# A change to a kernel

A Trainium2 kernel in raw Bass. Each change is traced through the code before it is run; then its result is given, and at the end why.

## The inputs

From the reference program:

~~~python
D_MODEL = 1024
BATCH = 1
SEQ = 512
DEPTH = 2
GRID_W = 64
CTX_LEN = 256
EPS = 1e-6
NEG = -1e30
Q_BLOCK = 128
ROPE_DIM = 64
ROPE_THETA = 10000.0
A_HEADS = 8
A_KV_HEADS = 2
A_HEAD_DIM = ROPE_DIM
A_WINDOW = 128
B_HEADS = 4
B_HEAD_DIM = ROPE_DIM
C_HEADS = 4
C_Q_RANK = 256
C_KV_RANK = 128
C_NOPE_DIM = 128
C_ROPE_DIM = ROPE_DIM
C_V_DIM = 128
D_HEADS = 8
D_HEAD_DIM = 64
D_WIN_ROWS = 8
D_WIN_COLS = 16
MIX_EVEN = A_HEADS * A_HEAD_DIM + B_HEADS * 2 * B_HEAD_DIM
MIX_ODD = C_HEADS * C_V_DIM + D_HEADS * D_HEAD_DIM
EVEN_SPLITS = (A_HEADS * A_HEAD_DIM, A_KV_HEADS * A_HEAD_DIM, A_KV_HEADS * A_HEAD_DIM, B_HEADS * 2 * B_HEAD_DIM, B_HEADS * 2 * B_HEAD_DIM, B_HEADS * 2 * B_HEAD_DIM, MIX_EVEN)
ODD_SPLITS = (C_Q_RANK, C_KV_RANK, C_ROPE_DIM, D_HEADS * D_HEAD_DIM, D_HEADS * D_HEAD_DIM, D_HEADS * D_HEAD_DIM, MIX_ODD)
IN_EVEN = sum(EVEN_SPLITS)
IN_ODD = sum(ODD_SPLITS)
HEAD_DIM = 64
LRU_WIDTH = 512
LRU_BLOCKS = 8
LRU_BLOCK = LRU_WIDTH // LRU_BLOCKS
def setup_inputs(seed=0):
    out = dict(first_inputs(seed))
    for name, value in second_inputs(seed + 1).items():
        if name != "x":
            out[name + "_2"] = value
    return out
def setup_inputs(seed=0):
    import zlib
    import numpy as np
    out = dict(_drawn_inputs(seed))
    spreads = {}
    factors = {'ev_norm_g': 6.452,
     'ev_b_ada': 2.707,
     'ev_a_sink': 8.0,
     'ev_b_lambda': 8.0,
     'ev_b_subln_g': 7.434,
     'od_norm_g': 8.0,
     'od_b_ada': 4.064,
     'od_c_q_norm_g': 8.0,
     'od_c_kv_norm_g': 8.0,
     'od_d_rpb': 8.0,
     'l0_norm_mix_2': 3.319,
     'l0_norm_ffn_2': 4.245,
     'l0_mod_b_2': 3.597,
     'l0_conv_b_2': 8.0,
     'l0_lru_ba_2': 8.0,
     'l0_lru_bx_2': 8.0,
     'l0_cmp_pe_k_2': 8.0,
     'l0_cmp_w1_k_2': 4.308,
     'l0_cmp_w2_k_2': 4.307,
     'l1_norm_mix_2': 5.349,
     'l1_norm_ffn_2': 4.345,
     'l1_mod_b_2': 5.687}
    for name, (base, spread) in spreads.items():
        noise = np.random.default_rng([zlib.crc32(name.encode()), seed]).standard_normal(out[name].shape)
        drawn = base * np.exp(spread * noise) if base else spread * noise
        out[name] = jnp.asarray(drawn.astype(out[name].dtype))
    for name, factor in factors.items():
        out[name] = (out[name] * factor).astype(out[name].dtype)
    return out
~~~

## The kernel

This version passes the check below. Parts that the changes do not touch are left out, as marked.

~~~python
from contextlib import ExitStack
import numpy as np
import concourse.bass as bass
from concourse import mybir
F32 = mybir.dt.float32
F32R = mybir.dt.float32r
ALU = mybir.AluOpType
ACT = mybir.ActivationFunctionType
AXX = mybir.AxisListType.X
NEG = -1e30
LOW = -3e38
EPS = 1e-6
# ... lines 13 to 20 left out
    at = 0
# ... lines 22 to 29 left out
C_ID, C_ONE, C_COS, C_SIN, C_MA, C_CMP, C_DM, C_ROT, C_VALID = 0, 128, 256, 768, 1280, 1920, 2044, 2108, 2236
# ... lines 31 to 35 left out
        self.at = {}
class Stream:
    def __init__(self, eng):
        self.eng = eng
        self.met = {}
        self.last = None
    def wait_ge(self, signal, event):
        if self.eng is None:
            return
        value = event if isinstance(event, int) else signal.at[event]
        if self.met.get(id(signal), 0) < value:
            self.met[id(signal)] = value
            self.eng.wait_ge(signal.sem, value)
    def then_inc(self, signal, event=None, by=1):
        signal.n += by
        if event is not None:
            signal.at[event] = signal.n
        if self.eng is not None:
            self.last.then_inc(signal.sem, by)
        return signal.n
    def matmul(self, out, lhsT, rhs, start, stop):
        if self.eng is not None:
            self.last = self.eng.matmul(out, lhsT, rhs, start=start, stop=stop, skip_group_check=True)
        return self
# ... lines 60 to 63 left out
    def activation(self, out, in_, func, bias=0.0, scale=1.0, accum=None):
        if self.eng is not None and accum is None:
            self.last = self.eng.activation(out, in_, func, bias=bias, scale=scale)
        elif self.eng is not None:
            self.last = self.eng.activation(out, in_, func, bias=bias, scale=scale, accum_out=accum)
        return self
    def tensor_tensor(self, out, a, b, op):
        if self.eng is not None:
            self.last = self.eng.tensor_tensor(out, a, b, op)
        return self
    def tensor_scalar(self, out, a, s1, s2, op0, op1=None):
        if self.eng is not None and op1 is None:
            self.last = self.eng.tensor_scalar(out, a, s1, None, op0)
        elif self.eng is not None:
            self.last = self.eng.tensor_scalar(out, a, s1, s2, op0, op1)
        return self
# ... lines 80 to 83 left out
    def tensor_copy(self, out, a):
        if self.eng is not None:
            self.last = self.eng.tensor_copy(out, a)
        return self
    def memset(self, out, value):
        if self.eng is not None:
            self.last = self.eng.memset(out, value)
        return self
    def reciprocal(self, out, a):
# ... lines 93 to 100 stand in the diff
        if self.eng is not None:
            self.last = self.eng.tensor_tensor_reduce(out, a, b, scale, init, op0, op1, accum)
        return self
# ... lines 104 to 135 left out
PLAN = _ring_plan()
# ... lines 137 to 147 left out
STAGES = {"ev": ("ev_ada", 0, ("c", "cc"), "ev_g"), "od": ("od_ada", 0, ("c", "cc"), "od_g"),
# ... lines 149 to 151 left out
    loads, steps, after = [], [], {}
    i = 0
    for st, (w, c0, cds, g) in STAGES.items():
# ... lines 155 to 185 left out
def program(nc, A, out_d):
    ctx = ExitStack()
    with ctx:
        def sb(name, n):
            return ctx.enter_context(nc.sbuf_tensor(name, [128, n], F32))
# ... lines 191 to 201 left out
        WK, WKr = sb2("WK", 7680)
        ACC = sb("ACC", 1024)
        GATE = sb("GATE", 2048)
# ... lines 205 to 211 stand in the diff
        act_value, act_exp = signal("act_value"), signal("act_exp")
        dve_value, dve_mod, dve_max, dve_probs = (
            signal(n) for n in ("dve_value", "dve_mod", "dve_max", "dve_probs"))
        pool_value = signal("pool_value")
# ... lines 216 to 229 left out
        where = {}
# ... lines 231 to 250 left out
        maskA = CN[:, C_MA:C_MA + 640]
        rotT = CN[:, C_ROT:C_ROT + 128]
        sk = small(8)
# ... lines 254 to 265 left out
        sink8 = small(8)
# ... lines 267 to 277 left out
        def Ht(k, a=0, b=768):
            return H[:, k * 768 + a:k * 768 + b]
        def wide(st):
            return st in ("ev", "od")
        def Hh(st, k, a=0, b=512):
            s = 768 if wide(st) else 512
            return Hr[:, k * s + a:k * s + b]
        def Hl(st, k, a=0, b=512, h=Hr, x=Xr, g=GBr, w=WKr):
            if wide(st):
                return g[:, 10752 + k * 768 + a:10752 + k * 768 + b] if k < 7 else w[:, 6144 + a:6144 + b]
            if k < 4:
                return h[:, 4096 + k * 512 + a:4096 + k * 512 + b]
            return x[:, 2048 + k * 512 + a:2048 + k * 512 + b]
# ... lines 291 to 296 left out
        def bank(i, a=0, b=512):
            return PS[:, i * 512 + a:i * 512 + b]
        def half(ap, h):
            return ap[64 * h:64 * h + 64, :]
# ... lines 301 to 334 left out
        def rest_on_pool(i):
            name, j, _ = PLAN[i]
# ... lines 337 to 339 left out
        def pairs_of(Q, K, c_pieces):
            return dict(q=[Q(0), Q(1)], halves=[0, 1],
                        heads=[[(col, w, [(None, K(k0, w))]) for col, k0, w in c_pieces] for h in range(2)])
        def seated(units, tag):
            for u, U in enumerate(units):
                alt, nh = (u + 1) % 2, len(U["heads"])
# ... lines 346 to 348 left out
                groups = []
# ... lines 350 to 356 left out
                for key in ("c0", "sink", "gate", "valid", "diff", "done"):
                    U.setdefault(key, 0 if key == "c0" else None)
            return units
        def P_at(u, h, a, b):
# ... lines 361 to 368 stand in the diff
            for t in range(4):
                for n in range(4):
# ... lines 371 to 374 left out
                    c0, c1 = (128 if n == 0 else 0), (640 if n < 3 else 512)
                    pv = []
                    for h in range(2):
                        for col, k0, w in pieces:
                            for z in range(w // 128):
                                v = va + (k0 // 128 + z) * 128 + h * 64
                                pv.append((h, col - c0 + z * 128, 128, Bg(v, v + 64),
                                           half(bank(6, n * 128, n * 128 + 128), h)))
# ... lines 383 to 389 stand in the diff
                           half(bank(7, n * 128, n * 128 + 128), h)) for h in range(2) for z in range(2)]
# ... lines 391 to 397 stand in the diff
        kb = lambda t, a, b: Bg(3072 + t * 768 + a, 3072 + t * 768 + b)
        vb = 6144
        def units_b():
            units = []
            for t in range(4):
                for s0, nq, ob, kl in ((0, 4, 6, [(0, 0, 512), (512, 512, 256)]), (512, 2, 7, [(0, 512, 256)])):
                    nk = sum(w for _, _, w in kl)
                    for n in range(nq):
                        pv = [(0, col + z * 128, 128,
                               Bg(vb + (k0 // 128 + z) * 512 + t * 128, vb + (k0 // 128 + z) * 512 + (t + 1) * 128),
                               bank(ob, n * 128, n * 128 + 128)) for col, k0, w in kl for z in range(w // 128)]
# ... lines 409 to 415 stand in the diff
        ckv = lambda k, a, b: WK[:, 3072 + a:3072 + b]
        sqw = lambda k, a, b: WK[:, 3840 + k * 768 + a:3840 + k * 768 + b]
# ... lines 418 to 422 left out
        def units_m():
            units = []
            for h in range(4):
                ob = 6 + h % 2
                for n in range(4):
                    heads = [[(k0, w, [(qn(h, n * 128, n * 128 + 128), kn(h, k0, k0 + w)), (None, kr(k0, k0 + w))])
                              for k0, w in ((0, 512), (512, 256))]]
                    pv = [(0, z * 128, 128, Bg(vm + z * 512 + h * 128, vm + z * 512 + (h + 1) * 128),
                           bank(ob, n * 128, n * 128 + 128)) for z in range(6)]
                    units.append(dict(heads=heads, halves=[h % 2],
                                      q=[half(qr(h // 2, n * 128, n * 128 + 128), h % 2)],
                                      nk=768, masks=[None], scale=192.0 ** -0.5, pv=pv, ob=ob, first=True, last=True,
                                      done=(h, 0, 512) if n == 3 else None))
# ... lines 436 to 444 left out
        def units_n():
            units = []
# ... lines 447 to 469 left out
        def units_s():
            units = []
            for t in range(4):
                ob = 6 + t % 2
                for n in range(4):
                    nk = (n + 1) * 128
                    for br in range(3):
# ... lines 477 to 493 left out
                        units.append(dict(**heads, nk=31 if br == 0 else nk, masks=[m, m], scale=0.125, pv=pv,
                                          gate=Bg(g0, g0 + 2), valid=(br == 0 and n == 0), first=br == 0,
                                          last=br == 2, ob=ob,
                                          done=(4 + t, 0, 512) if (n == 3 and br == 2) else None))
            return seated(units, "S")
        kk = lambda a, b: Bg(a, b)
        ki = lambda a, b: Bg(512 + a, 512 + b)
        qi = lambda t, a, b: Bg(1024 + t * 512 + a, 1024 + t * 512 + b)
# ... lines 502 to 507 left out
        def units_d():
            units = []
            for t in range(8):
                ob = 6 + t % 2
                for n in range(4):
                    nk = (n + 1) * 128
                    m = [(0, nk, maskA[:, 512:640] if n == 0 else MB(n))]
                    pv = [(h, z * 128, 128, Bg(v1 + z * 128 + h * 64, v1 + z * 128 + h * 64 + 64),
                           half(bank(ob, n * 128, n * 128 + 128), h)) for h in range(2) for z in range(n + 1)]
                    units.append(dict(**pairs_of(lambda h, t=t, n=n: half(q1(t, n * 128, n * 128 + 128), h),
                                                 lambda k0, w: kk(k0, k0 + w), [(0, 0, nk)]),
                                      nk=nk, masks=[m, m], scale=0.125, pv=pv, first=True, last=True, ob=ob,
                                      done=(t, 0, 512) if n == 3 else None))
            return seated(units, "D")
        UNITS = {"A": units_a(), "B": units_b(), "M": units_m(), "N": units_n(), "S": units_s(), "D": units_d()}
# ... lines 523 to 527 left out
            return WKr[:, 4608 + z % 2 * 1024:5120 + z % 2 * 1024]
# ... lines 529 to 534 stand in the diff
        def diff_steps(i):
# ... lines 536 to 541 stand in the diff
                if what == "kc":
                    return kc2[j][:, t * 512:(t + 1) * 512]
                at = (vb if what == "vb" else vd) + t * 512 + j * 256
                return Bg(at, at + 256)
            if tag in ("va", "vm", "v0"):
                at, w = {"va": (va, 128), "vm": (vm, 512), "v0": (v0, 256)}[tag]
                return Bg(at + t * w, at + (t + 1) * w)
            if tag in ("ka", "kr", "kk", "ki"):
                return {"ka": ka, "kr": kr, "kk": kk, "ki": ki}[tag](s0, s0 + n)
            if tag == "ax":
                return axp(t, 3, 515)
            if tag in ("ga", "gm", "ag"):
                return Gt(t, s0, s0 + n)
            return {"qa": qa, "qb": qb, "kb": kb, "cq": cq, "ckv": ckv, "qn": qn, "qr": qr, "kn": kn, "qd": qd,
                    "kd": kd, "q0": q0, "ks": ks, "qi": qi, "q1": q1}[tag](t, s0, s0 + n)
        def product(tag, t, s0, n):
            return bank(where["p", tag, t, s0], 0, n)
        def tensor(pe):
# ... lines 560 to 562 left out
            def next_bank(event, by):
                turn["at"] += 1
                b = turn["set"][turn["at"] % len(turn["set"])]
                take_bank(b, by)
                where[event] = b
                return b
# ... lines 569 to 618 left out
            def fm_split(st, i, m, tag, t, by, segs=LOC, then=None):
                Wh, Wl = split_weights(i, 8)
                c = slice(m * 128, (m + 1) * 128)
                for gi, (s0, n) in enumerate(segs):
                    b = next_bank(("p", tag, t, s0), by(s0))
                    for k in range(8):
                        pe.wait_ge(rest_signal(i), ("rest", i, k // 4))
                        wait_h(st, k, gi)
# ... lines 627 to 681 left out
                return lambda s0: [(dve_value, ("e", tag, t, s0))]
# ... lines 683 to 708 stand in the diff
                    by.setdefault(z[0], []).append(i)
                lists = list(by.values())
                order = [i for k in range(max(map(len, lists))) for l in lists for i in l[k:k + 1]]
                if U["first"]:
                    take_bank(U["ob"], [])
# ... lines 714 to 725 stand in the diff
            def attention(tag, extra=None):
                units, n = UNITS[tag], len(UNITS[tag])
                turn["set"] = [4, 5]
                for i in range(n + 6):
                    if i < n:
# ... lines 731 to 745 stand in the diff
                for t in range(n // 128):
                    for k, (sq, signal_, event) in enumerate(srcs):
# ... lines 748 to 1053 left out
            since(pe, "proj I")
            z = 0
            for n in range(1, 4):
# ... lines 1057 to 1064 stand in the diff
                for m in range(2):
                    t = 2 * j + m
# ... lines 1067 to 1078 left out
        def scalar(act):
# ... lines 1080 to 1087 left out
            def ada_step():
# ... lines 1089 to 1092 left out
                if what == "apply" and kind == 2:
                    for cd in cds:
                        slot, event = GATE_SLOT[st, cd], ("ada", st, grp, cd)
                        if st in GATE_BEFORE:
                            act.wait_ge(dve_value, ("gates done", GATE_BEFORE[st]))
# ... lines 1098 to 1103 left out
            def round_chunk(i):
# ... lines 1105 to 1110 left out
                for h, (w, hi, lo) in enumerate(split_views(i)):
                    act.activation(hi, w, ACT.Copy).then_inc(act_value, ("round", i, h))
# ... lines 1113 to 1116 left out
            def round_h(st, groups):
                for f in range(8):
                    for gi, (a, b) in enumerate(groups):
                        act.wait_ge(dve_value, ("mod_h", st, f, gi))
                        act.activation(Hh(st, f, a, b), Hl_plain(st, f, a, b), ACT.Copy)
                        act.then_inc(act_value, ("hh", st, f, gi))
                    if f == 3 and st != "ev":
                        round_chunk({"l0m": FIRST["l0_in1"], "l0f": FIRST["l0_gu"], "l1m": FIRST["l1_vw"],
                                     "l1f": FIRST["l1_gu"]}[st])
# ... lines 1126 to 1132 stand in the diff
                act.wait_ge(pe_product, ("p", tag, t, 0))
# ... lines 1134 to 1140 stand in the diff
            def tanh_gate(tag, t, segs):
                for s0, n in segs:
# ... lines 1143 to 1145 left out
            def exps(tag, u, U):
                nk, sm = U["nk"], sms[u % 4]
                for h in range(len(U["heads"])):
                    nm, su, e0 = sm[:, 2 + h:3 + h], sm[:, 4 + h:5 + h], sm[:, 6 + h:7 + h]
                    if U["masks"][h] is None:
                        at = U["sb"][h] * 512 + U["c0"]
                        src = PS[:, at:at + nk]
                        if u > 2:
                            act.wait_ge(pe_flipped, ("flip", tag, u - 3, len(UNITS[tag][u - 3]["groups"]) - 1))
# ... lines 1155 to 1161 stand in the diff
                        act.activation(e0, nm, ACT.Exp, bias=sk[:, s:s + 1], scale=1.0)
                        act.then_inc(act_exp, ("exp0", tag, u, h))
            def turned(tag, u, U):
# ... lines 1165 to 1170 stand in the diff
                                   ACT.Copy)
                    act.then_inc(act_value, ("pt", tag, u, gi))
            def attention(tag, extra=None, done=None):
                units, n = UNITS[tag], len(UNITS[tag])
                for i in range(n + 6):
                    if i < n:
                        exps(tag, i, units[i])
                    if extra is not None:
                        extra(i)
                    if 0 <= i - 2 < n:
                        turned(tag, i - 2, units[i - 2])
                    if 0 <= i - 3 < n and units[i - 3]["done"] and done is not None:
                        done(tag, i - 3, units[i - 3])
            def take_out(tag, u, U):
                t, s0, s1 = U["done"]
                if t % 2 == 0:
                    act.wait_ge(pe_attended, ("attended", tag, u))
                    act.activation(Gt(t, s0, s1), bank(U["ob"]), ACT.Copy).then_inc(act_value, ("o", tag, u))
            def ffn(st, gu, wd, each):
                round_h(st, ((0, 512),))
                close(of_act, "norm " + st)
                for f in range(22):
# ... lines 1193 to 1200 left out
                    act.activation(WK[:, f % 2 * 512:f % 2 * 512 + 512], product(gu, 2 * f, 0, 512), ACT.Tanh,
                                   scale=0.5).then_inc(act_value, ("tanh", gu, f))
# ... lines 1203 to 1225 left out
            for key in ("c", "cc", "c2"):
                act.activation(cond_th[key], vec(key, 0, 8), ACT.Tanh, scale=0.5).then_inc(act_value, ("cond", key))
# ... lines 1228 to 1232 left out
                norm_tile("ev", t, x_in, "x")
# ... lines 1234 to 1494 left out
        def vector(dve):
            cur = Cursor()
            def own(k):
                dve.wait_ge(dve_value, k)
# ... lines 1499 to 1536 left out
            def ada_apply(st, grp, kind, cds):
                half_ = grp % 2
                for cd in cds:
# ... lines 1540 to 1545 left out
                    else:
                        sv = scalev[st, cd][:, half_ * 4:half_ * 4 + 4]
                        own(dve.tensor_tensor(sv, ps, bias, ALU.add).then_inc(dve_value))
# ... lines 1549 to 1574 left out
            def norm_mod(st, groups):
# ... lines 1576 to 1581 left out
                for f in range(8):
                    for gi, (a, b) in enumerate(groups):
                        mods(st, f, cds[gi])
                        dve.wait_ge(pe_turned, ("turn", st, f, gi))
# ... lines 1586 to 1588 left out
                        dve.then_inc(dve_value, ("mod_h", st, f, gi))
# ... lines 1590 to 1593 left out
                              "l1f": FIRST["l1_gu"]}[st])
# ... lines 1595 to 1601 stand in the diff
            def rope(tag, t, segs):
                d, i = dest(tag, t, 0, 512), ROPES.index((tag, t)) % 2
                dve.wait_ge(pe_product, ("rot", tag, t))
                own(dve.tensor_tensor(d, bank(where["rot", tag, t]), sinT, ALU.mult).then_inc(
                    dve_value, ("rs", tag, t)))
                dve.wait_ge(pool_value, ("rc", tag, t))
                dve.tensor_tensor(d, d, WK[:, i * 1024 + 512:i * 1024 + 1024], ALU.add).then_inc(
# ... lines 1609 to 1617 left out
            def maxima(tag, u, U):
                nk, sm, sink = U["nk"], sms[u % 4], U["sink"]
                if u > 3:
# ... lines 1621 to 1647 stand in the diff
                for h in range(nh):
                    dve.wait_ge(act_exp, ("exp", tag, u, h))
                    if U["sink"] is not None:
                        dve.wait_ge(act_exp, ("exp0", tag, u, h))
                if U["sink"] is not None:
                    dve.wait_ge(dve_probs, dve.tensor_tensor(su, su, e0, ALU.add).then_inc(dve_probs))
                k = dve.reciprocal(r, su).then_inc(dve_probs)
# ... lines 1655 to 1673 left out
            def attention(tag, extra=None):
                units, n = UNITS[tag], len(UNITS[tag])
                for i in range(n + 6):
                    if i < n:
                        maxima(tag, i, units[i])
                    if extra is not None:
# ... lines 1680 to 1687 stand in the diff
                t, s0, s1 = U["done"]
                dve.wait_ge(pe_attended, ("attended", tag, u))
                g, o = Gt(t, s0, s1), bank(U["ob"], 0, s1 - s0)
# ... lines 1691 to 1767 left out
            lw = WK[:, 7256:7384]
# ... lines 1769 to 1775 stand in the diff
            dve.tensor_scalar(lamn, lamn, -LAM_INIT, None, ALU.add).then_inc(dve_value, "lam")
            for n, cd in enumerate(("c", "cc")):
# ... lines 1778 to 1781 left out
                norm_tile("ev", t)
# ... lines 1783 to 1785 left out
                dve.tensor_tensor(shiftv["ev", cd], bank(where["shift"], 0, 16)[:, n::2], vec("ev_b", 0, 8), ALU.add)
# ... lines 1787 to 1818 left out
            def sub_norms(i):
                for u, step in diff_steps(i):
# ... lines 1821 to 1824 left out
                    else:
                        dve.wait_ge(pe_product, ("spread", ("B", u)))
                        own(dve.scalar_tensor_tensor(o, o, gsub, bank(where["spread", ("B", u)], 0, n), ALU.mult,
                                                     ALU.mult).then_inc(dve_value, ("sub", "B", u)))
                        g = Gt(4 + t, s0, s0 + n)
                        dve.tensor_tensor(g, g, o, ALU.mult).then_inc(dve_value, ("y", "B", u))
# ... lines 1831 to 1902 left out
                dve.tensor_tensor(ex3, ex3, dm, ALU.add).then_inc(dve_value, ("bias", h))
# ... lines 1904 to 2108 left out
        def gpsimd(pool):
            cur = Cursor()
            def own():
                if pool_value.n:
                    pool.wait_ge(pool_value, pool_value.n)
# ... lines 2114 to 2149 left out
            def lower(st, gi, a, b):
                for f in range(8):
                    own()
                    pool.wait_ge(act_value, ("hh", st, f, gi))
                    pool.tensor_tensor(Hl(st, f, a, b), Hl_plain(st, f, a, b), Hh(st, f, a, b), ALU.subtract)
                    pool.then_inc(pool_value, ("hl", st, f, gi))
            def rope(tag, t):
                i = ROPES.index((tag, t))
                raw, rc = WK[:, i % 2 * 1024:i % 2 * 1024 + 512], WK[:, i % 2 * 1024 + 512:i % 2 * 1024 + 1024]
                own()
                if i > 1:
# ... lines 2161 to 2178 stand in the diff
                pool.wait_ge(dve_value, ("rs", key))
                pool.tensor_tensor(r, r, mhalf[:, 0:nt], ALU.pow).then_inc(pool_value, ("pow", key))
# ... lines 2181 to 2192 left out
            def ffn(st, gu, wd, each):
# ... lines 2194 to 2198 left out
                for fz in range(44):
# ... lines 2200 to 2205 left out
                    if fz == 22:
                        for t in range(4):
                            add(wd, t, 0, t, WK[:, 6144 + t % 3 * 512:6656 + t % 3 * 512])
                for t in range(4):
# ... lines 2210 to 2217 stand in the diff
            ada_until(ADA_AFTER["ev", 3])
# ... lines 2219 to 2228 left out
            for j in range(4):
                rest(4 + j)
                for m in range(2):
# ... lines 2232 to 2244 stand in the diff
                for t in range(4):
                    rope(tag, t)
                    ada(3)
            for j in range(2):
# ... lines 2249 to 2259 stand in the diff
            out_proj("ev_out", range(6), lambda t: norm_tile("od", t))
# ... lines 2261 to 2272 left out
            for t in range(8):
# ... lines 2274 to 2280 stand in the diff
                own()
                if h == 7:
                    pool.wait_ge(dve_value, ("taken", 6))
                pool.memset(raw_at(h), 0.0).then_inc(pool_value, ("raw", h))
# ... lines 2285 to 2288 left out
            for j in range(2):
# ... lines 2290 to 2299 stand in the diff
            def twice(t):
# ... lines 2301 to 2316 left out
            for t in range(4):
# ... lines 2318 to 2322 left out
                    pool.wait_ge(dve_value, ("lru", t - 2))
# ... lines 2324 to 2330 stand in the diff
            out_proj("l0_out", range(4), lambda t: norm_tile("l0f", t))
# ... lines 2332 to 2343 left out
            for t in range(4):
# ... lines 2345 to 2364 stand in the diff
            out_proj("l1_out", range(4), lambda t: norm_tile("l1f", t))
# ... lines 2366 to 2369 left out
        def sync(sp):
# ... lines 2371 to 2379 left out
            def ada_load(i):
                if i < len(ADA_LOADS):
                    w, j = ADA_LOADS[i]
                    sp.dma_start(ada_place(i), A[w][j]).then_inc(ada_landed(i), ("ada_in", i), 16)
            def ada_step():
# ... lines 2385 to 2388 left out
                if what == "chunk":
                    if kind == 2 and j == 0 and kh == 0:
                        w, c0 = STAGES[st][0], STAGES[st][1] + grp * 512
                        for n in rows:
                            sp.wait_ge(pool_value, ("acc", st, grp, n))
                            sp.dma_start(ACC[0:1, n * 512:(n + 1) * 512], A[w + "_b"][:, c0:c0 + 512])
                            sp.then_inc(bias_in[n], ("bias", st, grp, n), 16)
# ... lines 2396 to 2399 left out
            def load():
                i = ring_at[0]
                ring_at[0] += 1
                if i < len(PLAN):
# ... lines 2404 to 2407 left out
                    sp.dma_start(RING[:, s * 2048:s * 2048 + n], A[name][j]).then_inc(ring_in[s], ("ring", i), 16)
            def rpb(h):
                r = raw_at(h)
                for z in range(2):
                    src = bass.AP(tensor=A["rpb"].tensor, offset=h * 593 + 16, ap=[[1, 64], [31, 15], [1, 64]])
                    dst = r[64 * z:64 * z + 64, 64 * z:64 * z + 960].rearrange("p (r c) -> p r c", c=64)
                    sp.dma_start(dst, src).then_inc(rpb_in[h % 6], ("rpb", h), 16)
# ... lines 2415 to 2564 left out
    row, col = (s // 64).astype(np.float32), (s % 64).astype(np.float32)
# ... lines 2566 to 2669 left out
~~~

## The check

Each version is built for the chip and then run in the instruction-level simulator with its race detector on. The run must end, and the outputs must be finite and agree with the reference within bounds. A version can fail by a data race, a semaphore race, a deadlock, NaN or inf, wrong values, a read of memory that it has not written, or a refusal by the build. The simulator fills memory that was never written with NaN and refuses most reads of bytes that still belong to an earlier tile. The race detector takes semaphore waits and drains, with what follows from them, as order. Queue order serves between TensorE's matmuls and transposes, except in the row-tile case below; on another engine it does not order a compute instruction's write after an earlier compute instruction's read, whatever the distance. It also counts as data races, when nothing orders them, two engines on one PSUM bank and 32-partition quadrant, reads included; two matmuls from different row tiles of one tiling mode into one bank and quadrant; and two Pool instructions in which different Q7 cores both read or both write the same 16 partitions, the cores being counted from each operand's start partition. A wait on an engine's compute instruction covers its earlier compute instructions. Most reads of SBUF or PSUM bytes last written under another tensor's name are refused, padding included.

## Change 1, to the kernel above

~~~diff
--- before.py
+++ after.py
@@ -93,8 +93,10 @@
         if self.eng is not None:
             self.last = self.eng.reciprocal(out, a)
         return self
-    def tensor_reduce(self, out, a, axis, op):
-        if self.eng is not None:
+    def tensor_reduce(self, out, a, axis, op, negate=False):
+        if self.eng is not None and negate:
+            self.last = self.eng.tensor_reduce(out, a, axis, op, negate=True)
+        elif self.eng is not None:
             self.last = self.eng.tensor_reduce(out, a, axis, op)
         return self
     def tensor_tensor_reduce(self, out, a, b, scale, init, op0, op1, accum):
@@ -205,7 +207,6 @@
         CN = sb("CN", NCONST)
         VC = sb("VC", NVEC)
         SM = sb("SM", 400)
-        QZ = sb("QZ", 768)
         PS = ctx.enter_context(nc.psum_tensor("PS", [128, 4096], F32))
         pe_product, pe_turned, pe_scores, pe_flipped, pe_attended = (
             signal(n) for n in ("pe_product", "pe_turned", "pe_scores", "pe_flipped", "pe_attended"))
@@ -361,8 +362,6 @@
             return WK[:, (u % 3) * 1536 + h * 768 + a:(u % 3) * 1536 + h * 768 + b]
         def PT_at(u, i, a, b):
             return WK[:, 4608 + (u % 2) * 1536 + i * 128 + a:4608 + (u % 2) * 1536 + i * 128 + b]
-        def QZ_at(u, hf):
-            return QZ[:, (u % 3) * 256 + hf * 128:(u % 3) * 256 + hf * 128 + 128]
         qa, ka, va = (lambda t, a, b: Bg(t * 768 + a, t * 768 + b)), (lambda a, b: Bg(3072 + a, 3072 + b)), 3840
         def units_a():
             units = []
@@ -383,7 +382,7 @@
                     units.append(dict(
                         **pairs_of(lambda h, t=t, n=n: half(qa(t, n * 128, n * 128 + 128), h),
                                    lambda k0, w: ka(k0, k0 + w), pieces),
-                        nk=c1 - c0, c0=c0, masks=[[(0, c1 - c0, maskA[:, c0:c1])]] * 2, scale=0.125, sink=2 * t,
+                        nk=c1 - c0, c0=c0, masks=[[(0, c1 - c0, maskA[:, c0:c1])]] * 2, scale=1.0, sink=2 * t,
                         pv=pv, ob=6, first=True, last=True, done=(t, 0, 512) if n == 3 else None))
                 for n in range(2):
                     pv = [(h, z * 128, 128, Bg(va + (4 + z) * 128 + h * 64, va + (4 + z) * 128 + h * 64 + 64),
@@ -391,7 +390,7 @@
                     units.append(dict(
                         **pairs_of(lambda h, t=t, n=n: half(qa(t, 512 + n * 128, 640 + n * 128), h),
                                    lambda k0, w: ka(k0, k0 + w), [(0, 512, 256)]),
-                        nk=256, masks=[None] * 2, scale=0.125, sink=2 * t, pv=pv, ob=7,
+                        nk=256, masks=[None] * 2, scale=1.0, sink=2 * t, pv=pv, ob=7,
                         first=True, last=True, done=(t, 512, 768) if n == 1 else None))
             return seated(units, "A")
         qb = lambda t, a, b: Bg(t * 768 + a, t * 768 + b)
@@ -409,7 +408,7 @@
                         units.append(dict(
                             **pairs_of(lambda h, t=t, n=n, s0=s0: half(qb(t, s0 + n * 128, s0 + n * 128 + 128), h),
                                        lambda k0, w, t=t: kb(t, k0, k0 + w), kl),
-                            nk=nk, masks=[None] * 2, scale=0.125, pv=pv, diff=True, ob=ob, first=True, last=True,
+                            nk=nk, masks=[None] * 2, scale=1.0, pv=pv, diff=True, ob=ob, first=True, last=True,
                             done=(t, s0, nq * 128) if n == nq - 1 else None))
             return seated(units, "B")
         cq = lambda k, a, b: WK[:, 2048 + k * 512 + a:2048 + k * 512 + b]
@@ -529,6 +528,12 @@
         def attended_by(tag, u, U):
             on_act = tag == "B" or tag in ("S", "D") and U["done"][0] % 2 == 0
             return (act_value if on_act else dve_value), ("o", tag, u)
+        def pt_on_dve(u, gi):
+            return (u + gi) % 3 == 2
+        def pt_signal(u, gi):
+            return dve_value if pt_on_dve(u, gi) else act_value
+        def negated(tag, U):
+            return U["masks"][0] is not None
         B_DONE = [u for u, U in enumerate(UNITS["B"]) if U["done"]]
         def at_htmp(u):
             return B_DONE.index(u) % 2 * 1024
@@ -536,6 +541,8 @@
             return [(u, step) for u in B_DONE for step in (0, 1) if i == u + 5 + step]
         def on_act(tag, t, s0):
             return tag == "q1" or (t + s0 // 512 + (tag == "ki")) % 2 == 0
+        def scaled(tag):
+            return 0.125 if tag in ("qa", "qb") else 1.0
         def dest(tag, t, s0, n):
             if isinstance(tag, tuple):
                 what, j = tag
@@ -683,26 +690,30 @@
             def scores(tag, u, U):
                 nh = len(U["heads"])
                 for h in range(nh):
-                    z = QZ_at(u, U["halves"][h])
-                    pe.wait_ge(pool_value, ("qz", tag, u, h))
                     for d in range(U["nb"]):
                         by = (dve_max, ("masked", tag, u, h)) if U["masks"][h] is not None else (act_exp, ("exp", tag, u, h))
                         take_bank(U["sb"][h] + d, [by])
-                    for col, w, pairs in U["heads"][h]:
+                for z in range(len(U["heads"][0])):
+                    for h in range(nh):
+                        col, w, pairs = U["heads"][h][z]
                         at = U["sb"][h] * 512 + col
                         for j, (l, r) in enumerate(pairs):
-                            pe.matmul(PS[:, at:at + w], z if l is None else l, r, j == 0, j == len(pairs) - 1)
-                    pe.then_inc(pe_scores, ("scores", tag, u, h))
+                            if l is None:
+                                l, r = U["q"][h], half(r, U["halves"][h])
+                            pe.matmul(PS[:, at:at + w], l, r, j == 0, j == len(pairs) - 1)
+                        if z == len(U["heads"][0]) - 1:
+                            pe.then_inc(pe_scores, ("scores", tag, u, h))
             def turned(tag, u, U):
                 pe.wait_ge(dve_probs, ("probs", tag, u))
                 for gi, g in enumerate(U["groups"]):
-                    b = next_bank(("flip", tag, u, gi), [(act_value, ("pt", tag, u, gi))])
+                    b = next_bank(("flip", tag, u, gi), [(pt_signal(u, gi), ("pt", tag, u, gi))])
                     kw = U["pv"][g[0]][2]
                     for j, i in enumerate(g):
                         h, col = U["pv"][i][:2]
                         pe.transpose(bank(b, j * 128, (j + 1) * 128)[0:kw, :], P_at(u, h, col, col + kw), ident)
                     pe.then_inc(pe_flipped, ("flip", tag, u, gi))
-                    yield
+                    if gi == 1:
+                        yield
             def products(tag, u, U):
                 blocks, by = U["pv"], {}
                 for i, z in enumerate(blocks):
@@ -714,12 +725,10 @@
                 begun = set()
                 for z, i in enumerate(order):
                     h, col, kw, V, O = blocks[i]
-                    pe.wait_ge(act_value, ("pt", tag, u, U["of"][i]))
+                    pe.wait_ge(pt_signal(u, U["of"][i]), ("pt", tag, u, U["of"][i]))
                     pe.matmul(O, V, PT_at(u, i, 0, 128)[0:kw, :], U["first"] and h not in begun,
                               U["last"] and i == by[h][-1])
                     begun.add(h)
-                    if z % 4 == 3 and z < len(order) - 1:
-                        yield
                 pe.then_inc(pe_attended, ("attended", tag, u))
                 if U["done"]:
                     emptied[U["ob"]] = [attended_by(tag, u, U)]
@@ -731,15 +740,12 @@
                         scores(tag, i, units[i])
                     if extra is not None:
                         extra(i)
-                    a = turned(tag, i - 2, units[i - 2]) if 0 <= i - 2 < n else iter(())
-                    b = products(tag, i - 3, units[i - 3]) if 0 <= i - 3 < n else iter(())
-                    going = True
-                    while going:
-                        going = False
-                        for g in (a, b):
-                            for _ in g:
-                                going = True
-                                break
+                    flips = turned(tag, i - 2, units[i - 2]) if 0 <= i - 2 < n else iter(())
+                    next(flips, None)
+                    if 0 <= i - 3 < n:
+                        products(tag, i - 3, units[i - 3])
+                    for _ in flips:
+                        pass
                 turn["set"] = list(range(8))
             def sum_squares(key, srcs, n, by):
                 b = next_bank(("sq", key), by)
@@ -1057,8 +1063,8 @@
                 w = (n + 1) * 128
                 for h in range(8):
                     b = next_bank(("idx", z), [(act_value, ("idx", z))])
-                    pe.wait_ge(pool_value, ("qz", "I", z))
-                    pe.matmul(bank(b, 0, w), QZ_at(z, h % 2), ki(0, w), True, True)
+                    pe.matmul(bank(b, 0, w), half(qi(h // 2, n * 128, n * 128 + 128), h % 2), half(ki(0, w), h % 2),
+                              True, True)
                     pe.then_inc(pe_scores, ("idx", z))
                     z += 1
             for j in range(4):
@@ -1126,7 +1132,7 @@
             def copy_out(tag, t, s0, n):
                 if on_act(tag, t, s0):
                     act.wait_ge(pe_product, ("p", tag, t, s0))
-                    act.activation(dest(tag, t, s0, n), product(tag, t, s0, n), ACT.Copy)
+                    act.activation(dest(tag, t, s0, n), product(tag, t, s0, n), ACT.Copy, scale=scaled(tag))
                     act.then_inc(act_value, ("e", tag, t, s0))
             def rope(tag, t, segs):
                 r = ROPES.index((tag, t))
@@ -1134,7 +1140,8 @@
                 if r > 1:
                     act.wait_ge(dve_value, ("e", *ROPES[r - 2], 0))
                     act.wait_ge(pe_product, ("rot", *ROPES[r - 2]))
-                act.activation(WK[:, r % 2 * 1024:r % 2 * 1024 + 512], product(tag, t, 0, 512), ACT.Copy)
+                act.activation(WK[:, r % 2 * 1024:r % 2 * 1024 + 512], product(tag, t, 0, 512), ACT.Copy,
+                               scale=scaled(tag))
                 act.then_inc(act_value, ("raw", tag, t))
                 for s0, n in segs[1:]:
                     copy_out(tag, t, s0, n)
@@ -1155,7 +1162,8 @@
                     else:
                         src = P_at(u, h, 0, nk)
                     act.wait_ge(dve_max, ("max", tag, u, h))
-                    act.activation(P_at(u, h, 0, nk), src, ACT.Exp, bias=nm, scale=U["scale"], accum=su)
+                    act.activation(P_at(u, h, 0, nk), src, ACT.Exp, bias=nm,
+                                   scale=-1.0 if negated(tag, U) else U["scale"], accum=su)
                     act.then_inc(act_exp, ("exp", tag, u, h))
                     if U["sink"] is not None:
                         s = U["sink"] + h
@@ -1165,6 +1173,8 @@
                 if u > 1:
                     act.wait_ge(pe_attended, ("attended", tag, u - 2))
                 for gi, g in enumerate(U["groups"]):
+                    if pt_on_dve(u, gi):
+                        continue
                     kw, b = U["pv"][g[0]][2], where["flip", tag, u, gi]
                     act.wait_ge(pe_flipped, ("flip", tag, u, gi))
                     act.activation(PT_at(u, g[0], 0, len(g) * 128)[0:kw, :], bank(b, 0, len(g) * 128)[0:kw, :],
@@ -1595,7 +1605,10 @@
             def copy_out(tag, t, s0, n):
                 if not on_act(tag, t, s0):
                     dve.wait_ge(pe_product, ("p", tag, t, s0))
-                    dve.tensor_copy(dest(tag, t, s0, n), product(tag, t, s0, n))
+                    if scaled(tag) == 1.0:
+                        dve.tensor_copy(dest(tag, t, s0, n), product(tag, t, s0, n))
+                    else:
+                        dve.tensor_scalar(dest(tag, t, s0, n), product(tag, t, s0, n), scaled(tag), None, ALU.mult)
                     dve.then_inc(dve_value, ("e", tag, t, s0))
             def copied(tag, t, s0):
                 return act_value if on_act(tag, t, s0) else dve_value
@@ -1621,27 +1634,31 @@
                     dve.wait_ge(dve_probs, ("probs", tag, u - 4))
                 for h in range(len(U["heads"])):
                     at = U["sb"][h] * 512 + U["c0"]
-                    S, m, nm = PS[:, at:at + nk], sm[:, h:h + 1], sm[:, 2 + h:3 + h]
+                    S, nm = PS[:, at:at + nk], sm[:, 2 + h:3 + h]
                     dve.wait_ge(pe_scores, ("scores", tag, u, h))
-                    if U["masks"][h] is None:
-                        k = dve.tensor_reduce(m, S, AXX, ALU.max).then_inc(dve_max)
-                    else:
+                    if negated(tag, U):
                         if u > 2:
                             dve.wait_ge(pe_flipped, ("flip", tag, u - 3, len(UNITS[tag][u - 3]["groups"]) - 1))
                         if tag == "N":
                             own(("bias", 2 * (u // 4) + h))
-                        init = LOW
+                        init = -LOW
                         for a0, a1, mask in U["masks"][h]:
-                            dve.tensor_tensor_reduce(P_at(u, h, a0, a1), S[:, a0:a1], mask, 1.0, init, ALU.add,
-                                                     ALU.max, m)
+                            if init is nm:
+                                dve.wait_ge(dve_max, ("masked", tag, u, h))
+                            dve.tensor_tensor_reduce(P_at(u, h, a0, a1), S[:, a0:a1], mask, -U["scale"], init, ALU.add,
+                                                     ALU.min, nm)
                             k = dve.then_inc(dve_max, ("masked", tag, u, h))
-                            dve.wait_ge(dve_max, k)
-                            init = m
-                    dve.wait_ge(dve_max, k)
+                            init = nm
+                    elif U["scale"] == 1.0:
+                        k = dve.tensor_reduce(nm, S, AXX, ALU.max, negate=True).then_inc(dve_max)
+                    else:
+                        m = sm[:, h:h + 1]
+                        dve.wait_ge(dve_max, dve.tensor_reduce(m, S, AXX, ALU.max).then_inc(dve_max))
+                        k = dve.tensor_scalar(nm, m, -U["scale"], None, ALU.mult).then_inc(dve_max)
                     if sink is not None:
-                        k = dve.tensor_tensor(m, m, sink8[:, sink + h:sink + h + 1], ALU.max).then_inc(dve_max)
                         dve.wait_ge(dve_max, k)
-                    dve.tensor_scalar(nm, m, -U["scale"], None, ALU.mult).then_inc(dve_max, ("max", tag, u, h))
+                        dve.tensor_tensor(nm, nm, sink8[:, sink + h:sink + h + 1], ALU.min).then_inc(dve_max)
+                    dve_max.at["max", tag, u, h] = dve_max.n
             def weigh(tag, u, U):
                 nk, nh, sm = U["nk"], len(U["heads"]), sms[u % 4]
                 su, e0, r = sm[:, 4:4 + nh], sm[:, 6:6 + nh], sm[:, 8:8 + nh]
@@ -1680,8 +1697,22 @@
                         extra(i)
                     if 0 <= i - 1 < n:
                         weigh(tag, i - 1, units[i - 1])
+                    if 0 <= i - 2 < n:
+                        turned(tag, i - 2, units[i - 2])
                     if 0 <= i - 3 < n and units[i - 3]["done"]:
                         take_out(tag, i - 3, units[i - 3])
+            def turned(tag, u, U):
+                for gi, g in enumerate(U["groups"]):
+                    if pt_on_dve(u, gi):
+                        kw, b = U["pv"][g[0]][2], where["flip", tag, u, gi]
+                        if u > 1:
+                            dve.wait_ge(pe_attended, ("attended", tag, u - 2))
+                        if tag == "N" and u < 2:
+                            own(("bias", 5))
+                        dve.wait_ge(pe_flipped, ("flip", tag, u, gi))
+                        dve.tensor_copy(PT_at(u, g[0], 0, len(g) * 128)[0:kw, :],
+                                        bank(b, 0, len(g) * 128)[0:kw, :])
+                        dve.then_inc(dve_value, ("pt", tag, u, gi))
             def take_out(tag, u, U):
                 if attended_by(tag, u, U)[0] is act_value:
                     return
@@ -1769,7 +1800,7 @@
             dve.tensor_tensor(lw[:, 0:64], blam[:, 0:64], blam[:, 64:128], ALU.mult).then_inc(dve_value)
             own(dve.tensor_tensor(lw[:, 64:128], blam[:, 128:192], blam[:, 192:256], ALU.mult).then_inc(dve_value))
             dve.tensor_reduce(l2, lw.rearrange("p (a b) -> p a b", a=2), AXX, ALU.add).then_inc(dve_value, "lam sums")
-            dve.tensor_scalar(sink8, sk, 8.0, None, ALU.mult).then_inc(dve_value)
+            dve.tensor_scalar(sink8, sk, -1.0, None, ALU.mult).then_inc(dve_value)
             dve.tensor_scalar(gsub, vec("subln"), (1.0 - LAM_INIT) * 0.5, None, ALU.mult).then_inc(dve_value)
             dve.wait_ge(act_value, "lam exps")
             own(dve.tensor_tensor(lamn, l2[:, 1:2], l2[:, 0:1], ALU.subtract).then_inc(dve_value))
@@ -2161,18 +2192,6 @@
                     pool.wait_ge(dve_value, ("e", *ROPES[i - 2], 0))
                 pool.wait_ge(act_value, ("raw", tag, t))
                 pool.tensor_tensor(rc, raw, cosT, ALU.mult).then_inc(pool_value, ("rc", tag, t))
-            def attention(tag, extra=None):
-                units, n = UNITS[tag], len(UNITS[tag])
-                for u in range(n + 6):
-                    if u < n:
-                        for h, q in enumerate(units[u]["q"]):
-                            own()
-                            if u > 2:
-                                pool.wait_ge(pe_scores, ("scores", tag, u - 3, len(units[u - 3]["heads"]) - 1))
-                            hf = units[u]["halves"][h]
-                            pool.tensor_copy(half(QZ_at(u, hf), hf), q).then_inc(pool_value, ("qz", tag, u, h))
-                    if extra is not None:
-                        extra(u)
             def power(key, i, nt):
                 r = cn_r[i % 2][:, 0:nt]
                 own()
@@ -2210,8 +2229,6 @@
                     add(wd, t, 1, 4 + t, WK[:, 6144 + (4 + t) % 3 * 512:6656 + (4 + t) % 3 * 512])
                     each(t)
             pool.memset(mhalf, -0.5).then_inc(pool_value)
-            own()
-            pool.memset(QZ[:, :], 0.0).then_inc(pool_value)
             ada(6)
             for t in range(6):
                 norm_tile("ev", t)
@@ -2232,13 +2249,10 @@
                     ada(2)
             close(of_pool, "proj A")
             since(pool, "proj A")
-            def whole(i):
-                if i < 8:
-                    k = (i - 1) % 8
-                    own()
-                    pool.tensor_tensor(Ht(k), Hh("ev", k, 0, 768), Hl("ev", k, 0, 768), ALU.add)
-                    pool.then_inc(pool_value, ("whole", k))
-            attention("A", whole)
+            for k in (7, 0, 1, 2, 3, 4, 5, 6):
+                own()
+                pool.tensor_tensor(Ht(k), Hh("ev", k, 0, 768), Hl("ev", k, 0, 768), ALU.add)
+                pool.then_inc(pool_value, ("whole", k))
             close(of_pool, "att A")
             since(pool, "att A")
             for tag in ("qb", "kb"):
@@ -2249,11 +2263,8 @@
                 ada(3)
             close(of_pool, "proj B")
             since(pool, "proj B")
-            def powers(i):
-                for u, step in diff_steps(i):
-                    if step == 0:
-                        power(("B", u), B_DONE.index(u), UNITS["B"][u]["done"][2] // 128)
-            attention("B", powers)
+            for i, u in enumerate(B_DONE):
+                power(("B", u), i, UNITS["B"][u]["done"][2] // 128)
             ada_until(ADA_AFTER["ev", 5])
             close(of_pool, "att B")
             since(pool, "att B")
@@ -2274,7 +2285,6 @@
                 ada(3)
             close(of_pool, "proj M")
             since(pool, "proj M")
-            attention("M")
             close(of_pool, "att M")
             since(pool, "att M")
             def clear_raw(h):
@@ -2290,10 +2300,7 @@
                 ada(3)
             close(of_pool, "proj N")
             since(pool, "proj N")
-            def last_bias(i):
-                if i == 4:
-                    clear_raw(7)
-            attention("N", last_bias)
+            clear_raw(7)
             ada_until(ADA_AFTER["od", 5])
             close(of_pool, "att N")
             since(pool, "att N")
@@ -2324,7 +2331,6 @@
                 pool.tensor_scalar(sq, u, -1.0, 0.0, ALU.mult, ALU.max).then_inc(pool_value, ("lru sq", t))
             close(of_pool, "proj S")
             since(pool, "proj S")
-            attention("S")
             ada_until(ADA_AFTER["l0m", 5])
             close(of_pool, "att S")
             since(pool, "att S")
@@ -2345,20 +2351,10 @@
                 ada(3)
             close(of_pool, "proj I")
             since(pool, "proj I")
-            z = 0
-            for n in range(1, 4):
-                for h in range(8):
-                    own()
-                    if z > 2:
-                        pool.wait_ge(pe_scores, ("idx", z - 3))
-                    pool.tensor_copy(half(QZ_at(z, h % 2), h % 2), half(qi(h // 2, n * 128, n * 128 + 128), h % 2))
-                    pool.then_inc(pool_value, ("qz", "I", z))
-                    z += 1
             for j in range(4):
                 rest(FIRST["l1_in"] + 3 + j)
             close(of_pool, "proj D")
             since(pool, "proj D")
-            attention("D")
             ada_until(ADA_AFTER["l1m", 5])
             close(of_pool, "att D")
             since(pool, "att D")
~~~

### Trace

1. Hunks in order.
- `tensor_reduce` gains `negate`.
- `QZ` (768 columns of SBUF) and `QZ_at` go.
- Units A and B take `scale=1.0`.
- `pt_on_dve`, `pt_signal`, `negated` and `scaled` are added.
- PE `scores` runs pieces outside heads and uses 64-row operands. `turned` yields once, `products` never, and `attention` orders flips and products by hand. The indexer matmul uses halves.
- ACT copies take a scale, the exponential takes -1.0 for masked units, and `turned` skips some groups.
- DVE `copy_out` scales, `maxima` is rewritten, a `turned` is added, and `sink8` becomes -`sk`.
- Pool loses the memset, its `attention` and the indexer copies. `whole`, `powers` and `clear_raw(7)` become straight code.

2. Arithmetic of masked units. `tensor_tensor_reduce(P, S, mask, -U["scale"], init, ALU.add, ALU.min, nm)` with `init = -LOW` = 3e38. Taking scale as a factor on the sum, P = -s(S+mask) and nm = -s·max. ACT then forms exp(-P + nm), the former value. A fully masked row gives P = nm = 1.25e29 at s = 0.125, so exp(0), as before. The second mask piece waits on `("masked", tag, u, h)`, whose `at` was just rewritten by the first piece's `then_inc`; other engines need its last value. Closed by that rewrite.

3. Units A and B. `scaled` gives 0.125 for `qa` and `qb`, in ACT's `raw` copy, ACT's `copy_out` and DVE's `tensor_scalar`. Rotation is linear, so cos and sin terms carry the factor. The sink is nm = min(-max, -sk), and `e0` = exp(nm + sk). With `masks=[None]` the result is `negate=True`, scale 1.0. Units M keep 192^-0.5 and the two-step form. Values agree.

4. Could 64-row scores collide? Heads 0 and 1 start at partitions 0 and 64, so they are different row tiles. Each head takes its own banks, `take_bank(U["sb"][h] + d, [by])`, and the wait for a bank's previous user is an exp or masked event that itself waited for that unit's scores. In M a 128-row matmul is followed by a 64-row one into the same bank. Those are different tiling modes, while the check counts row tiles of one mode. The indexer's `next_bank` waits on `("idx", z)` before reuse. Contracting only the half drops products that were zero before. These close.

5. Deadlock with PT copies split. For u = 0, 1, 2: (u+gi)%3 == 2 sends group 2 of unit 0, group 1 of unit 1 and group 0 of unit 2 to DVE. In iteration i PE does scores(i), flips(i-2) groups 0 and 1, products(i-3), then the remaining flips. DVE does maxima(i), weigh(i-1), turned(i-2). Maxima(i) may need the last flip of i-3. With a third group that flip needs pt(i-3, 0), copied in iteration i-1 by DVE or ACT, before maxima(i). Products(i-3) also need copies from iteration i-1. ACT runs exps(i) ahead of turned(i-2), and exps(i) needs DVE's maxima(i) and likewise flips only of i-3. No cycle, for first, middle or draining trips.

6. PSUM banks 4 and 5: `next_bank` records `pt_signal(u, gi)`, matching whichever engine copies. DVE and ACT copies therefore touch a bank only between flip and refill. The Trainium skill's page on PSUM says any two engines on one bank and quadrant collide, reads included; here the events separate them.

7. New DVE writes to `PT_at`. For u > 1 there is a wait on `("attended", tag, u - 2)`. For u < 2 in N there is `own(("bias", 5))`. What of A at u < 2? Slot 0 is WK 4608..6143 and slot 1 is WK 6144..7679. The other user of slot 1 is found in `Hl`: for st "ev" and k = 7 it returns `w[:, 6144 + a:6144 + b]` with w = `WKr`, so columns 6144..6911.

8. Who reads that tile during A? Pool: `for k in (7, 0, 1, ...)`: `pool.tensor_tensor(Ht(k), Hh("ev", k, 0, 768), Hl("ev", k, 0, 768), ALU.add)`. Its first trip reads WK 6144..6911. It stands after `close(of_pool, "proj A")`, so another engine's wait for Pool's end of "proj A" does not cover it.

9. What ordered it before? The old Pool loop did qz(A,0), then `whole(0)` with k = (0-1)%8 = 7, then `own()` and qz(A,1). PE's scores(1) did `pe.wait_ge(pool_value, ("qz", tag, u, h))`. So scores(1), and through it exp(1), probs(1), flip(1) and PT(1), followed the read of `Hl` 7. Both the copy and PE's wait are deleted.

10. What orders it now? PT(1) group 0 is WK 6144..6655, since (1+0)%3 = 1 puts it on ACT, and group 1 starts at 6656 on DVE, (1+1)%3 = 2. ACT's `turned` has `if u > 1` on attended, false at u = 1, then `pe_flipped`. That goes back to `dve_probs`, `act_exp`, `dve_max` and `pe_scores`, none of which now waits on a Pool event later than "proj A". DVE's `turned` has the N clause only. The event `("whole", 7)` is incremented, but no printed line waits on it. The calls to `attention("A")` on ACT, DVE and PE are left out, so a wait there is not visible.

11. Is it a matter of timing? Pool probably finishes k = 7 early, so the values may well be right. The race detector wants a semaphore path, and engines are independent processors by the Trainium skill's architecture page. A write of WK 6144.. by ACT and DVE against Pool's read has no path in the printed lines.

12. Remaining Pool places. `clear_raw(7)` keeps `pool.wait_ge(dve_value, ("taken", 6))`, so coming early changes nothing provided that event frees the bytes; `raw_at` is left out. `power` keeps its wait on `("rs", key)`. The order of `B_DONE` is unchanged. PE's removed qz waits covered nothing else printed. Operands are legal: 64-row slices start at 0 or 64 on both matmul inputs, and DVE copies 4-byte elements from PSUM.

13. Weighing: arithmetic, banks and waiting cycles close. The one open fault is the lost path from Pool's read of `Hl("ev", 7)` to PT slot 1 in unit 1 of A, early in the run and independent of values. An unseen wait on `("whole", 7)` that reached both ACT's and DVE's copies would close it; the printed lines do not contain one. The forecast is a data race on WK columns 6144..6911.

Verdict before the run: it fails with a data race (chance of passing: 36 in 100).

### Result

The version failed with a data race.

~~~text
RaceCondition: Single-core race (core 0)
WRITE(WK) without proper synchronization with prior op READ(WKr_53) which is Pool instruction #54, but this WRITE is only synchronized with Pool instructions through #53.
Prior Instruction I-19061 :  PL TensorTensor wait:S[pool_value]>=48 out=[dt.float32@H_set+5376:[[6144, 128], [1, 768]]] in=[dt.float32r@Hr_50_set+5376:[[6144, 128], [1, 768]], dt.float32r@WKr_53_set+6144:[[7680, 128], [1, 768]]] op=AluOpType.add  update:S[pool_value]++1
Current Instruction I-13806 : DVE TensorCopy wait:S[pe_flipped]>=4 out=[dt.float32@WK_set+6656:[[7680, 128], [1, 512]]] in=[dt.float32@PS_set+2048:[[4096, 128], [1, 512]]]  update:S[dve_value]++1
~~~

## Trying a fix

Steps 7 to 10 found this. Pool instruction #54 is `whole` for k = 7, reading WK 6144..6911; the DVE `TensorCopy` after `pe_flipped` >= 4 is group 1 of A's unit 1, writing 6656..7167. In the printed lines ACT's group 0 at 6144 lacks the same order, so PE's flips should supply it.

~~~diff
--- before.py
+++ after.py
@@ -705,4 +705,6 @@
                             pe.then_inc(pe_scores, ("scores", tag, u, h))
             def turned(tag, u, U):
+                if tag == "A" and u == 1:
+                    pe.wait_ge(pool_value, ("whole", 7))
                 pe.wait_ge(dve_probs, ("probs", tag, u))
                 for gi, g in enumerate(U["groups"]):
~~~

Every PT copy of unit 1, on ACT or DVE, waits for its flip, and the flips now wait for Pool's read; slot 1 is not written earlier. Pool's k = 7 step needs nothing from attention A as printed, so no cycle appears. The main risk is a second lost Pool order that this race hid, above all `clear_raw(7)` or the early ada work, whose helper lines are left out. Chance of passing: 77 in 100.

The patched version passed the check.

The run confirms that order from Pool's read to unit 1's flips closes the race; the patched version was not run on a chip. The patch cures the fault and keeps the change. PE's later work queues behind the wait too. "ACT's group 0 at 6144 lacks the same order" is said of the printed lines only, and left-out lines may hold a wait: the message names only DVE. A wait in DVE's `turned` would order the reported pair.

## Why change 1 failed

The deciding rule is the check's: semaphore waits give order between engines. In the passing kernel `whole(0)` came before Pool's qz of unit 1. `own()` ordered the two, and PE's scores waited on that qz, so every PT write of unit 1 followed the read. The change deletes that copy and that wait. DVE's copy to WK 6656..7167 then has Pool order only through instruction #53, while the read is #54.

A chip could be harmed too: the Trainium skill's architecture page calls unsynchronised concurrent access to the same memory a real hazard. Whether the copy would actually overtake the read was not tested on a chip.

The trace in hindsight. The forecast was right. Steps 7 to 10 decided it: slot 1 over `Hl` 7, the lost qz wait, and no Pool wait in DVE's `turned`.

Step 10 reasoned with the `attention("A")` calls left out. The message's "only synchronized with Pool instructions through #53" bears it out for DVE's copy and for the flip which that copy waits on. Step 11's "ACT and DVE" pairs ACT's copy with the read as well, while the message names only DVE. The patched version orders both through PE's flips, so its pass does not show whether ACT needed it.

Step 13's forecast of WK columns 6144..6911 is wider than the reported pair: that is the range of the read, and the two share 6656 to 6911. The pass bears out the closing of steps 4 to 6 for the simulator only. It also shows no second race behind the first, the one the try feared at `clear_raw(7)` included.

To carry over. When removing an engine's copies and the waits on them, list the other instructions on that engine which those waits also covered, and check each buffer they read against every later writer, and each buffer they write against every later reader and writer, for an order that remains.
